# A change to a kernel

A Trainium2 kernel in raw Bass. Each change is traced through the code before it is run; then its result is given, and at the end why.

## The inputs

From the reference program:

~~~python
D_MODEL = 1024
BATCH = 1
SEQ = 256
DEPTH = 2
HEAD_DIM = 64
N_HEADS = D_MODEL // HEAD_DIM
SB_HEADS = N_HEADS // 2
NSA_HEADS = N_HEADS - SB_HEADS
NSA_KV_GROUPS = 2
FOX_HEADS = N_HEADS
CMP_LEN = 32
CMP_STRIDE = 16
SEL_LEN = 64
SEL_TOP = 16
WINDOW = 512
N_BRANCH = 3
Q_BLOCK = 128
ROPE_THETA = 500000.0
ROT_DIM = HEAD_DIM // 4
D_FF = 256 * ((8 * D_MODEL // 3 + 255) // 256)
CONV_WIDTH = 3
NORM_EPS = 1e-6
N_EVEN = (DEPTH + 1) // 2
N_ODD = DEPTH // 2
SB_W = SB_HEADS * HEAD_DIM
NSA_QW = NSA_HEADS * HEAD_DIM
NSA_KVW = NSA_KV_GROUPS * HEAD_DIM
EVEN_SPLITS = (SB_W, SB_W, SB_W, NSA_QW) + (NSA_KVW,) * 6 + (NSA_HEADS * N_BRANCH,)
EVEN_IN = sum(EVEN_SPLITS)
FOX_W = FOX_HEADS * HEAD_DIM
ODD_SPLITS = (FOX_W, FOX_W, FOX_W, FOX_HEADS)
ODD_IN = sum(ODD_SPLITS)
N_A_LAYERS = DEPTH // 2
N_B_LAYERS = DEPTH - N_A_LAYERS
D_FF_2 = 2816
A_HEADS = 8
A_KEY_DIM = 128
A_VAL_DIM = D_MODEL // A_HEADS
A_FORGET_DIM = A_HEADS * A_KEY_DIM
A_CHUNK = 64
B_GROUPS = 3
def setup_inputs(seed=0):
    out = dict(first_inputs(seed))
    for name, value in second_inputs(seed + 1).items():
        if name != "x":
            out[name + "_2"] = value
    return out
def setup_inputs(seed=0):
    import zlib
    import numpy as np
    out = dict(_drawn_inputs(seed))
    spreads = {}
    factors = {'ev_cmp_pos_k': 8.0, 'ffn_conv_b': 3.286, 'k_gain_2': 4.075, 'b_q_gain_2': 3.897}
    for name, (base, spread) in spreads.items():
        noise = np.random.default_rng([zlib.crc32(name.encode()), seed]).standard_normal(out[name].shape)
        drawn = base * np.exp(spread * noise) if base else spread * noise
        out[name] = jnp.asarray(drawn.astype(out[name].dtype))
    for name, factor in factors.items():
        out[name] = (out[name] * factor).astype(out[name].dtype)
    return out
~~~

## The kernel

This version passes the check below. Parts that the changes do not touch are left out, as marked.

~~~python
import math
from contextlib import ExitStack
import numpy as np
import concourse.bass as bass
from concourse import mybir
P = 128
T = 256
D = 1024
KT = D // P
DFF = 2816
CW = 256
NJ = DFF // CW
RING = 3
EPS = 1e-6
NEG = -1.0e30
DH = 64
N_CMP = 15
# ... lines 18 to 27 left out
GAIN_ROW = {"even": 0, "fox": 8, "conv0": 16, "conv1": 24, "final": 32, "kv": 40, "glu0": 48, "hgrn": 56,
# ... lines 29 to 105 left out
def build(nc, A, out, plan=PLAN):
    ctx = ExitStack()
    with ctx:
# ... lines 109 to 111 left out
        def sem(name):
            return ctx.enter_context(nc.semaphore(name))
# ... lines 114 to 116 left out
        lo = [sb(f"lo{i}", [P, 2048], F32R) for i in range(RING)]
# ... lines 118 to 127 left out
        eps_c, one_c = sb("eps_c", [P, 1]), sb("one_c", [P, 1])
# ... lines 129 to 131 left out
        bank = [ctx.enter_context(nc.psum_tensor(f"bank{i}", [P, 512], F32)) for i in range(8)]
        arena = sb("arena", [P, ARENA])
        top = [0]
        def take(*shape, at=None):
            n = int(np.prod(shape))
            o = top[0] if at is None else at
            top[0] = o + n
            assert top[0] <= ARENA, top[0]
            v = arena[:, o:o + n]
            if len(shape) == 2:
                return v.rearrange("p (a b) -> p a b", a=shape[0])
            if len(shape) == 3:
                return v.rearrange("p (a b c) -> p a b c", a=shape[0], b=shape[1])
            return v
# ... lines 146 to 167 left out
        chunk_mul = sem("chunk_mul")
# ... lines 169 to 276 left out
        def split_lo(eng, ns, n, it=0):
            eng.wait_ge(hi_ok, n + 1 + CHUNKS_TURN * it)
            w = words[n]
            ns.tensor_tensor(lo[n % RING][:, 0:w], ring[n % RING][:, 0:w], hi[n % RING][:, 0:w].bitcast(F32),
# ... lines 281 to 292 left out
        before = {plan[i + 1] if i + 1 < len(plan) else "end": plan[i] for i in range(len(plan))}
        def slot(n, width=CW, of=None):
            return (ring if of is None else of)[n % RING][:, 0:KT * width].rearrange("p (k n) -> p k n", k=KT)
        def product(out_, lh, ll, rh, rl, start, stop, **kw):
            nc.tensor.matmul(out_, lh, rh, start=start, stop=False, **kw)
            nc.tensor.matmul(out_, lh, rl, start=False, stop=False, **kw)
            return nc.tensor.matmul(out_, ll, rh, start=False, stop=stop, **kw)
        soft_sem = {k: sem("soft_" + k) for k in ("qk", "masked", "max", "exp", "rec", "p", "turned", "pt", "pv", "oh", "o")}
        soft_total = dict.fromkeys(soft_sem, 0)
        class Soft:
            def __init__(self, units, ns, late, att, pt, nm, rr, copies, held=(), woven=False):
                self.woven = woven
                self.units, self.ns, self.late, self.att, self.pt, self.nm, self.rr = units, ns, late, att, pt, nm, rr
# ... lines 306 to 316 stand in the diff
                        "rec": n + gates, "p": 2 * n, "turned": 2 * n * ns, "pt": 2 * n * ns,
                        "pv": n * ns, "oh": pairs - len(held), "o": pairs}
                self.base = {k: soft_total[k] for k in adds}
                for k, m in adds.items():
                    soft_total[k] += m
            def at(self, k, n):
                return soft_sem[k], self.base[k] + n
            def hook(self, where, eng_name, i, eng):
                if i in where[eng_name]:
                    where[eng_name][i](eng)
# ... lines 327 to 330 left out
        def soft_pe(pe, s):
            U, ns = len(s.units), s.ns
            def scores(i, g):
                un = s.units[i]
                cum = un.get("cum")
                one = cum is None
                w = i * ns + g
                if w >= 1:
                    pe.wait_ge(*s.at("masked", 2 * w - 1))
# ... lines 340 to 349 left out
            def turn(j, g):
                w = j * ns + g
                if g == 0 and j in s.turn_after:
                    pe.wait_ge(*s.turn_after[j])
                for e in range(2):
                    if g == 0:
                        pe.wait_ge(*s.at("p", 2 * j + e + 1))
                    if w >= 1:
                        pe.wait_ge(*s.at("pt", 2 * (w - 1) + e + 1))
# ... lines 359 to 361 left out
                    nc.tensor.transpose(B[:, T:384], a[:, P:T], ident[:, :]).then_inc(soft_sem["turned"], 1)
                if w >= 1:
                    pv(w - 1)
            def pv(w):
                u, g = divmod(w, ns)
                un = s.units[u]
                pe.wait_ge(*s.at("pt", 2 * w + 2))
                if un["first"] and g == 0 and un["pair"] >= 2:
                    pe.wait_ge(*s.at("o", un["pair"] - 1))
# ... lines 371 to 383 left out
            for i in range(U + s.lag):
                s.hook(s.before, "pe", i, pe)
                for g in range(ns):
                    if i < U:
                        if g == 0 and s.units[i].get("ready") is not None:
                            pe.wait_ge(*s.units[i]["ready"])
                        scores(i, g)
                    if (i, g) in s.step:
                        s.step[i, g](pe)
                    if i >= s.lag and (i not in s.exps_first or s.woven):
                        turn(i - s.lag, g)
                if i >= s.lag and i in s.exps_first and not s.woven:
                    for g in range(ns):
                        turn(i - s.lag, g)
                s.hook(s.after, "pe", i, pe)
            pv(U * ns - 1)
        def scaled(s, u, e):
            a, rr = s.att[u % s.nr][e], s.rr[:, 2 * (u % 4) + e, :]
            return [(a[:, :, c0:c1], a[:, :, c0:c1], rr[:, r:r + 1].unsqueeze(2).broadcast_to([P, s.ns, c1 - c0]))
                    for c0, c1, r in ((0, T, 3), (T, 384, 2))]
        def soft_pool(pool, s):
            for u in range(len(s.units)):
                pool.wait_ge(*s.at("rec", u + 1))
                for e in range(2):
                    for out, exps, r in scaled(s, u, e):
                        last = nc.gpsimd.tensor_tensor(out, exps, r, ALU.mult)
                    last.then_inc(soft_sem["p"], 1)
        def soft_dve(dve, s):
            U, ns = len(s.units), s.ns
            nrec = [0]
            def masks(i):
# ... lines 415 to 425 stand in the diff
                    for e in range(2):
                        nc.vector.tensor_tensor(a[e][:, g, :], soft_bank(w, e)[:, 0:384], un["subs"][e][g]["add"],
                                                ALU.add).then_inc(soft_sem["masked"], 1)
                if s.woven and i >= 1:
                    weights(i - 1)
                for e in range(2):
                    dve.wait_ge(*s.at("masked", 2 * ns * (i + 1) - 1 + e))
                    nm = s.nm[:, 2 * (i % 4) + e, :]
# ... lines 434 to 436 left out
            def rec_step(ins):
                ins.then_inc(soft_sem["rec"], 1)
                nrec[0] += 1
                dve.wait_ge(*s.at("rec", nrec[0]))
            def weights(u):
                un = s.units[u]
                both = s.rr[:, 2 * (u % 4):2 * (u % 4) + 2, :]
                dve.wait_ge(*s.at("exp", 2 * u + 2))
                rec_step(nc.vector.reciprocal(both[:, :, 2:4], both[:, :, 0:2]))
                if un.get("gate") is not None:
                    rec_step(nc.vector.tensor_tensor(both[:, :, 2:4], both[:, :, 2:4], un["gate"], ALU.mult))
                if not s.woven:
                    for e in range(2):
                        for out, exps, r in scaled(s, u, e):
                            last = nc.vector.tensor_tensor(out, exps, r, ALU.mult)
                        last.then_inc(soft_sem["p"], 1)
            def pair_low(u):
                if not s.units[u]["last"]:
                    return
                pair = s.units[u]["pair"]
                if pair < len(s.held):
                    dve.wait_ge(*s.at("pv", ns * (u + 1)))
                    nc.vector.tensor_copy(s.held[pair], soft_out(pair)).then_inc(soft_sem["o"], 1)
                    return
                dve.wait_ge(*s.at("oh", pair + 1 - len(s.held)))
                h, l, src = s.copies(pair, soft_out(pair))
                nc.vector.tensor_tensor(l, src, h.bitcast(F32), ALU.subtract).then_inc(soft_sem["o"], 1)
# ... lines 464 to 474 stand in the diff
                elif not s.late:
                    weights(i)
                s.hook(s.after, "dve", i, dve)
            for u in range(lows, U):
                pair_low(u)
        def soft_act(act, s):
            U, ns = len(s.units), s.ns
            def pair_out(u):
                un = s.units[u]
                if un["last"] and un["pair"] >= len(s.held):
# ... lines 485 to 492 stand in the diff
                    nc.scalar.activation(a[:, :, T:384], a[:, :, T:384], ACT.Exp, bias=nm[:, 0:1],
                                         accum_out=rr[:, 0:1]).then_inc(soft_sem["exp"], 1)
            def turned(j, parts=None):
                for g in range(ns) if parts is None else parts:
                    w = j * ns + g
                    for e in range(2):
                        act.wait_ge(*s.at("turned", 2 * w + e + 1))
                        if w >= 2:
                            act.wait_ge(*s.at("pv", w - 1))
                        nc.scalar.activation(s.pt[w % 2][e], bank[4 + e][:, 0:384], ACT.Copy).then_inc(soft_sem["pt"], 1)
            for i in range(U + s.lag):
# ... lines 504 to 519 stand in the diff
                    exps(u)
                if s.late:
                    s.hook(s.mid, "act", i, act)
                if j >= 0:
                    turned(j)
                if not s.late:
                    s.hook(s.mid, "act", i, act)
                if i not in s.exps_first and 0 <= u < U:
                    exps(u)
                if j >= 1:
                    pair_out(j - 1)
                s.hook(s.after, "act", i, act)
            pair_out(U - 1)
# ... lines 533 to 545 left out
        def pe_half(pe, n, B, mode, h, width=CW, first=None, tiles=None):
            if h == 0:
                wait_split(pe, n)
            wh, wl = slot(n, width, hi), slot(n, width, lo)
            for k in range(KT):
                if first is not None and h == 0 and k % 2 == 0:
                    pe.wait_ge(xg_new, first + k // 2 + 1)
                if tiles is not None and h == 0:
                    tiles(k)
                if mode == "fm":
                    m = min(P, width - h * P)
                    e = slice(h * P, h * P + m)
                    last = product(B[0:m, h * T:(h + 1) * T], wh[:, k, e], wl[:, k, e], xh[:, k, :], xl[:, k, :],
                                   k == 0, k == KT - 1)
                else:
                    tt = slice(h * P, (h + 1) * P)
                    last = product(B[:, h * CW:h * CW + width], xh[:, k, tt], xl[:, k, tt], wh[:, k, :], wl[:, k, :],
                                   k == 0, k == KT - 1)
            if h == 1 or (mode == "fm" and width <= P):
                last.then_inc(chunk_mul, 1)
# ... lines 566 to 568 left out
        def pe_part_of(pe, n, B, h, ks, tiles):
            if h == 0 and 0 in ks:
                wait_split(pe, n)
                nc.tensor.matmul(B[:, :], zero16[:, :], zero16[:, :].unsqueeze(1).broadcast_to([1, 4, P]), start=True,
                                 stop=False, skip_group_check=True)
            wh, wl = slot(n, CW, hi), slot(n, CW, lo)
            e = slice(h * P, (h + 1) * P)
            for k in ks:
                tiles(k)
                last = product(B[:, h * T:(h + 1) * T], wh[:, k, e], wl[:, k, e], xh[:, k, :], xl[:, k, :],
                               False, k == KT - 1, skip_group_check=True)
            if h == 1 and KT - 1 in ks:
                last.then_inc(chunk_mul, 1)
        def pe_residual(pe, b, n0, tiles):
            for i in range(4):
                pe_chunk(pe, n0 + i, bank[4 + i], "fm", tiles=tiles if i == 0 else None)
        def first_xg(b):
            return info[b]["prep"]["xg0"]
        def ff_in(pe, j, par, n, F, first, it=None):
            if first is None:
                pe.wait_ge(ff_read, 2 * (F + j))
            for h in range(2):
                wait_split(pe, n + h, it)
                wh, wl = slot(n + h, of=hi), slot(n + h, of=lo)
                B = bank[2 * par + h]
# ... lines 594 to 636 left out
        def dve_ff_step(dve, b, j, par, F, first, conv, it=None):
# ... lines 638 to 655 left out
            if conv is not None:
                layer, G = conv
                C = 3 * (G + j)
# ... lines 659 to 683 left out
        def act_ff_step(act, b, j, par, F, first, conv, it=None):
# ... lines 685 to 694 left out
            else:
                layer, G = conv
                act.wait_ge(ff_conv, 3 * (G + j) + 3)
                for e in range(2):
                    last = nc.scalar.activation(ff_s[:, par, e, :], ff_c[:, par, e, :], ACT.Silu,
                                                bias=convv[:, layer, bass.ds(2 * j + (3 * (DFF // P) + e), 1)])
# ... lines 701 to 724 left out
        def dve_prep(dve, b, scale):
# ... lines 726 to 733 left out
            for i in range(4):
                xs = x[:, 2 * i:2 * i + 2, :]
                if r["kind"] == "add":
# ... lines 737 to 741 left out
                    else:
                        nc.vector.scalar_tensor_tensor(xs, y, scale, xs, ALU.mult, ALU.add).then_inc(x_new, 1)
# ... lines 744 to 758 left out
            nc.vector.tensor_tensor(ssum[:, 0:4, :], sq[:, 0:4, :], sq[:, 4:8, :], ALU.add).then_inc(sum_step, 1)
            dve.wait_ge(sum_step, s0 + 1)
            nc.vector.tensor_tensor(ssum[:, 4:6, :], ssum[:, 0:2, :], ssum[:, 2:4, :], ALU.add).then_inc(sum_step, 1)
            dve.wait_ge(sum_step, s0 + 2)
            nc.vector.tensor_tensor(ssq[:, :], ssum[:, 4, :], ssum[:, 5, :], ALU.add).then_inc(ssq_new, 1)
            if b == FINAL:
                dve.wait_ge(fin_act, 8)
                nc.vector.tensor_tensor(fin_s[:, 0:4, :], fin_x2[:, 0:4, :], fin_x2[:, 4:8, :], ALU.add).then_inc(fin_dve, 1)
                dve.wait_ge(fin_dve, 1)
                nc.vector.tensor_tensor(fin_s[:, 4:6, :], fin_s[:, 0:2, :], fin_s[:, 2:4, :], ALU.add).then_inc(fin_dve, 1)
                dve.wait_ge(fin_dve, 2)
                nc.vector.tensor_tensor(fin_q, fin_s[:, 4, :], fin_s[:, 5, :], ALU.add).then_inc(fin_dve, 1)
        def dve_rs(dve, b):
# ... lines 772 to 788 left out
                nc.vector.reciprocal(std_c[:, :], fin_vc)
                nc.vector.reciprocal(std_b[:, :], fin_vb).then_inc(fin_dve, 1)
                dve.wait_ge(fin_dve, 7)
                nc.vector.tensor_tensor(rs_c[:, :], std_c[:, :], fin_rc, ALU.mult)
                nc.vector.tensor_tensor(rs_b[:, :], std_b[:, :], fin_rb, ALU.mult).then_inc(rs_new, 1)
                dve.wait_ge(rs_new, st)
                return
            nc.vector.reciprocal(rs_c[:, :], std_c[:, :])
# ... lines 797 to 803 stand in the diff
            r = info[b]["prep"]
            if outputs_in_xh(r):
                hi_until(act, r["y"][2][1] + 2 if b != "end" else total_chunks - 1)
            if b == "end":
                return
            if b == FINAL:
                act.wait_ge(vec_ok, 4)
            if info[b]["c0"] > 0:
                act.wait_ge(chunk_mul, info[b]["c0"] - (2 if r["kind"] == "add" and not outputs_in_xh(r) else 0))
            if b == plan[0]:
                hi_until(act, 0)
            for i in range(4):
                if r["kind"] != "regain":
                    act.wait_ge(x_new, r["x0"] + i + 1)
                for e in range(2):
                    t = 2 * i + e
                    last = nc.scalar.activation(xh[:, t, :], x[:, t, :], ACT.Copy, scale=gain_of(b, t))
# ... lines 821 to 826 left out
            if b == FINAL:
                for t in range(KT):
                    nc.scalar.activation(fin_x2[:, t, :], x[:, t, :], ACT.Square,
                                         scale=vecs[:, GAIN_ROW["final"] + t:GAIN_ROW["final"] + t + 1]).then_inc(fin_act, 1)
            act.wait_ge(stat_new, r["st"] + 1)
            nc.scalar.activation(std_c[:, :], bank[7][:, T:T + 2], ACT.Sqrt, bias=eps_c[:, :])
            nc.scalar.activation(std_b[:, :], bank[7][:, 0:T], ACT.Sqrt, bias=eps_c[:, :]).then_inc(std_new, 1)
            if b == FINAL:
                act.wait_ge(fin_dve, 6)
                nc.scalar.activation(fin_vc, fin_vc, ACT.Sqrt, bias=eps_c[:, :])
                nc.scalar.activation(fin_vb, fin_vb, ACT.Sqrt, bias=eps_c[:, :]).then_inc(fin_act, 1)
        def make_even():
# ... lines 839 to 852 left out
            RT = take(2, T)
# ... lines 854 to 857 left out
            pt = [[take(384) for _ in range(2)] for _ in range(2)]
            NM, RR = take(8, 2), take(8, 4)
# ... lines 860 to 863 left out
            consts, C, const_in = block_consts("even")
# ... lines 865 to 890 left out
            for p in range(4):
                g = p // 2
                for br in range(2):
                    un = {"pair": p, "first": br == 0, "last": br == 1, "gate": gates[:, 2 * p:2 * p + 2, :, 1 + br],
# ... lines 895 to 900 left out
            soft = Soft(units, 1, True, att, pt, NM, RR, lambda p, y: (xh[:, 4 + p, :], xl[:, 4 + p, :], y))
# ... lines 902 to 905 left out
            def pe_part(pe):
                for c in range(12):
# ... lines 908 to 914 left out
                    B = bank[c % 4]
# ... lines 916 to 953 left out
                def sb_scores(h):
                    pb = (h % 2) * DH
# ... lines 956 to 976 left out
                for i, h in enumerate(sb_heads):
                    pe.wait_ge(lk_ok, i + 1)
                    B, L = bank[h], LK[:, h, :]
# ... lines 980 to 985 left out
                for i, h in enumerate(sb_heads):
                    pb = (h % 2) * DH
# ... lines 988 to 994 left out
                for h in range(8):
                    pb = (h % 2) * DH
# ... lines 997 to 1011 left out
            def dve_part(dve):
# ... lines 1013 to 1016 left out
                for c in range(11):
# ... lines 1018 to 1021 left out
                    B = bank[c % 4][:, :].rearrange("p (e t) -> p e t", e=2)
# ... lines 1023 to 1069 left out
                bias = C["cmp_bias"][:, :].rearrange("p (t c) -> p t c", t=2).unsqueeze(1).broadcast_to([P, 4, 2, N_CMP])
# ... lines 1071 to 1073 left out
                def step(ins, n):
# ... lines 1075 to 1149 left out
        def make_fox():
            top[0] = 0
            Q, KF, V = take(8, T), take(8, T), take(2, D)
# ... lines 1153 to 1156 left out
            pt = [[take(384) for _ in range(2)] for _ in range(2)]
            NM, RR = take(8, 2), take(8, 4)
            consts, C, const_in = block_consts("fox")
# ... lines 1160 to 1172 left out
            N_HELD = 2
            HELD = take(N_HELD, T)
            held_h, held_l = sem("fx_held_h"), sem("fx_held_l")
            soft = Soft(units, 1, True, att, pt, NM, RR, lambda p, y: (xh[:, p, :], xl[:, p, :], y),
# ... lines 1177 to 1179 left out
            early = {0: 4, 1: 6, 2: 7, 3: 9, 4: 10, 5: 12}
            mid = {0: 5, 2: 8, 4: 11}
# ... lines 1182 to 1185 left out
            def dve_project(dve, c, B):
                g, m = group_of(c)
                dve.wait_ge(chunk_mul, n0 + c + 1)
                dst, scale = (Q, DH ** -0.5) if m == 0 else (KF, 1.0)
# ... lines 1190 to 1201 left out
            def pe_early(i):
                def run(pe):
                    if i % 2 == 0:
                        pe.wait_ge(pj_fm, 3 + i)
                        pe.wait_ge(pj_tm, 1 + i // 2)
                    if i in early:
                        pe.wait_ge(*of_chunk(early[i] - 1))
                        pe_project(pe, early[i])
                return run
            def pe_mid(i):
                def run(pe):
                    pe.wait_ge(*of_chunk(mid[i] - 1))
                    pe_project(pe, mid[i])
# ... lines 1215 to 1293 left out
        def make_hgrn():
            top[0] = 0
            FP, SG, KK, Q, GG = (take(8, T) for _ in range(5))
# ... lines 1297 to 1301 left out
            consts, C, const_in = block_consts("hgrn")
            mean_e = take(P)
            mean_ok = sem("hg_mean_ok")
# ... lines 1305 to 1320 left out
            def level_pe(pe, l):
# ... lines 1322 to 1327 left out
                for i, (kind, lv, t, hh) in enumerate(by_level[l]):
# ... lines 1329 to 1331 left out
                    B = bank[4 + g % 3]
# ... lines 1333 to 1343 left out
            def pe_part(pe):
                done = 0
# ... lines 1346 to 1373 left out
            def dve_part(dve):
                rs2 = rs_b[:, :].unsqueeze(1).broadcast_to([P, 2, T])
                nc.vector.memset(mean_e[:, :], 1.0 / P).then_inc(mean_ok, 1)
                def evac(c):
                    lo_until(dve, n0 + c + 2)
                    dve.wait_ge(chunk_mul, n0 + c + 1)
                    B = bank[c % 4][:, :].rearrange("p (e t) -> p e t", e=2)
# ... lines 1381 to 1417 left out
                def take_out(l):
                    for i, (kind, lv, t, hh) in enumerate(by_level[l]):
                        g = first_of[l] + i
                        dve.wait_ge(l_mm, g + 1)
                        B = bank[4 + g % 3][:, :].rearrange("p (h t) -> p h t", h=4)
                        hs = slice(4 * hh, 4 * hh + 4)
                        dst = SBt[:, hs, :] if t and kind != "cross" else SA[:, hs, 0:P]
                        m = C["level"][:, lv * P:(lv + 1) * P]
                        if kind == "diag":
                            ins = nc.vector.tensor_tensor(dst, B, m.unsqueeze(1).broadcast_to([P, 4, P]), ALU.mult)
                        elif kind == "cross":
                            ins = nc.vector.tensor_copy(SA[:, hs, P:T], B)
                        else:
                            ins = nc.vector.copy_predicated(dst, m.bitcast(U32).unsqueeze(1).broadcast_to([P, 4, P]), B)
                        ins.then_inc(l_s, 1)
# ... lines 1433 to 1460 left out
            def act_part(act):
# ... lines 1462 to 1501 left out
                for p in range(4):
                    act.wait_ge(o_rn, p + 1)
                    nc.scalar.activation(RN[:, 2 * p:2 * p + 2, :], RN[:, 2 * p:2 * p + 2, :], ACT.Exp,
                                         scale=-0.5).then_inc(o_rn, 1)
# ... lines 1506 to 1525 left out
        def make_head_norm(tag, dst, gain, tmp_sq, tmp_r, block_c, reverse=False):
            s = {k: sem(f"{tag}_{k}") for k in ("lin", "sqr", "mean", "log", "rec", "done")}
            n0, st = info[tag]["c0"], info[tag]["st"]
            consts, C, const_in = block_c
            def mean(pe, c):
                if c == 0:
                    pe.wait_ge(const_in, 16)
                pe.wait_ge(s["sqr"], c + 1)
                if c >= 2:
                    pe.wait_ge(s["log"], c - 1)
                nc.tensor.matmul(bank[4 + c % 2][:, :], C["block64"][:, :], tmp_sq[c % 2], start=True,
                                 stop=True).then_inc(s["mean"], 1)
# ... lines 1538 to 1552 left out
            def dve_part(dve):
                rs2 = rs_b[:, :].unsqueeze(1).broadcast_to([P, 2, T])
                for c in range(12):
                    lo_until(dve, n0 + c + 2)
                    dve.wait_ge(chunk_mul, n0 + c + 1)
                    B = bank[c % 4][:, :].rearrange("p (e t) -> p e t", e=2)
# ... lines 1559 to 1585 left out
        rel_rows = nc.dram_tensor("rel_rows", (16, 3 * 384), F32, kind="Internal").ap() if "kv" in plan else None
        rel_sent = sem("rel_sent") if "kv" in plan else None
        def make_kv():
# ... lines 1589 to 1591 left out
            consts, C, const_in = block_consts("kv")
            n0 = info["kv"]["c0"]
            lin, sqr, mean_ok, log_ok, rec_ok, done = (sem("kv_" + k) for k in ("lin", "sqr", "mean", "log", "rec", "done"))
            small_in, rel_mm, rel_ok, v_ok = sem("kv_small_in"), sem("kv_rel_mm"), sem("kv_rel_ok"), sem("kv_v")
            def pe_part(pe):
                for c in range(24):
# ... lines 1598 to 1600 left out
                    def mean():
                        if k == 0:
                            pe.wait_ge(const_in, 16)
                        pe.wait_ge(sqr, k + 1)
                        if k >= 2:
                            pe.wait_ge(log_ok, k - 1)
                        nc.tensor.matmul(bank[4 + k % 2][:, :], C["block64"][:, :], tmp_sq[k % 2], start=True,
                                         stop=True).then_inc(mean_ok, 1)
                    early = value and k > 0
# ... lines 1610 to 1628 left out
                pe.wait_ge(log_ok, 12)
                pe.wait_ge(rel_ok, 3)
            def dve_part(dve):
                rs2 = rs_b[:, :].unsqueeze(1).broadcast_to([P, 2, T])
                for k in range(12):
# ... lines 1634 to 1639 left out
                    dve.wait_ge(rec_ok, k + 1)
                    gain = vecs[:, ROW_KG + k // 4:ROW_KG + k // 4 + 1]
                    nc.vector.scalar_tensor_tensor(two, two, gain, tmp_r[k % 2], ALU.mult, ALU.mult).then_inc(done, 1)
                    if 6 <= k < 9:
# ... lines 1644 to 1646 left out
                        nc.vector.tensor_tensor(RV[0:16, g, :], bank[6 + g % 2][0:16, 0:384], RM[0:16, g, :],
                                                ALU.add).then_inc(rel_ok, 1)
                lo_until(dve, n0 + 25)
            def act_part(act):
                act.dma_start(consts, A["consts_kv"]).then_inc(const_in, 16)
# ... lines 1652 to 1655 left out
                for k in range(12):
                    hi_until(act, n0 + 2 * k + 2)
                    act.wait_ge(lin, k + 1)
                    if k >= 2:
                        act.wait_ge(mean_ok, k - 1)
                    nc.scalar.activation(tmp_sq[k % 2], DK[:, 2 * k:2 * k + 2, :], ACT.Square).then_inc(sqr, 1)
                    hi_until(act, n0 + 2 * k + 3)
                    act.wait_ge(mean_ok, k + 1)
                    if k >= 2:
                        act.wait_ge(done, k - 1)
                    nc.scalar.activation(tmp_r[k % 2], bank[4 + k % 2][:, :].rearrange("p (e t) -> p e t", e=2),
                                         ACT.Ln, bias=eps_c[:, :]).then_inc(log_ok, 1)
                    act.wait_ge(log_ok, k + 1)
                    nc.scalar.activation(tmp_r[k % 2], tmp_r[k % 2], ACT.Exp, scale=-0.5).then_inc(rec_ok, 1)
                    act.wait_ge(chunk_mul, n0 + 2 * k + 2)
                    for t in range(2):
                        last = nc.scalar.activation(DV[:, t, k * CW:(k + 1) * CW],
                                                    bank[(2 * k + 1) % 4][:, t * CW:(t + 1) * CW], ACT.Copy, scale=rs_c[:, t:t + 1])
                    last.then_inc(v_ok, 1)
                    if k == 9:
                        act.wait_ge(rel_ok, 3)
                        act.dma_start(rel_rows.rearrange("h (g u) -> h g u", g=3), RV[0:16, :, :]).then_inc(rel_sent, 16)
                act.wait_ge(rel_sent, 16)
            return {"pe": pe_part, "dve": dve_part, "act": act_part}
        def make_dilated():
            top[0] = F0
            DQ = take(2, 6, T)
            RT = [take(2, T) for _ in range(3)]
# ... lines 1684 to 1694 stand in the diff
                return turned_round(h)[:, 0], turned_round(l)[:, 0], y3.rearrange("p e (a b) -> p e a b", a=2)[:, 0]
# ... lines 1696 to 1735 stand in the diff
                for h in range(2):
                    half(c, h)(pe)
            def take_out(dve, c):
                lo_until(dve, n0 + c + 2)
                dve.wait_ge(chunk_mul, n0 + c + 1)
                if c >= 6:
                    dve.wait_ge(*soft.at("qk", 3 * (2 * (c // 3) - 2)))
                d2, B, r2 = (turned_round(queries(c)),
                             *(v.rearrange("p e (a b) -> p e a b", a=2) for v in (
                                 bank_of(c)[:, :].rearrange("p (e t) -> p e t", e=2),
# ... lines 1746 to 1754 stand in the diff
                if c >= 3:
# ... lines 1756 to 1792 stand in the diff
                dve.wait_ge(held_h, 1)
                nc.vector.tensor_tensor(turned_round(xl[:, 0:N_HELD, :]),
                                        DK[:, 0:N_HELD, :].rearrange("p e (a b) -> p e a b", a=2),
                                        turned_round(xh[:, 0:N_HELD, :]).bitcast(F32), ALU.subtract).then_inc(held_l, 1)
            def held_high(act):
                act.wait_ge(*soft.at("o", N_HELD))
# ... lines 1799 to 1837 stand in the diff
                pe_stats(pe, "dilated")
# ... lines 1839 to 1849 stand in the diff
                for c in range(4):
                    take_out(dve, c)
                norms(dve, 0)
                soft_dve(dve, soft)
            def act_part(act):
                act.dma_start(consts, A["consts_dilated"]).then_inc(const_in, 16)
# ... lines 1856 to 1861 stand in the diff
            return {"pe": pe_part, "dve": dve_part, "act": act_part, "sp": sp_part, "pool": lambda pool: soft_pool(pool, soft)}
        makers = {"even": make_even, "fox": make_fox, "hgrn": make_hgrn, "kv": make_kv, "dilated": make_dilated}
        parts = {b: makers[b]() for b in plan if b in makers}
        block = ctx.enter_context(nc.Block())
        @block.sync
        def _(sp):
            sp.dma_start(ident[:, :], A["ident"]).then_inc(first_in, 16)
            sp.dma_start(vec_in[0:VEC_ROWS, 0, :], A["vec_rows"]).then_inc(first_in, 16)
            for l in range(2):
                sp.dma_start(vec_in[0:CONV_ROWS, 1 + l, :], A["conv_rows"][l]).then_inc(first_in, 16)
            sp.dma_start(x_rows, A["x"].rearrange("(a p) d -> p a d", p=P)).then_inc(x_tok, 16)
            def free(n, it=None):
                if it is not None or n >= RING:
                    wait_split(sp, n - RING, it)
            def load(n, w, c, it=None):
                free(n, it)
                src = w[bass.ds(c * P, P), :] if it is not None else w[c * P:(c + 1) * P, :]
                sp.dma_start(ring[n % RING][:, :], src).then_inc(chunk_in[n % RING], 16)
            def load_narrow(n, w, width):
                free(n)
                sp.dma_start(ring[n % RING][:, 0:KT * width], w).then_inc(chunk_in[n % RING], 16)
# ... lines 1883 to 1907 left out
            sp.wait_ge(out_sent, 16 * 2)
        @block.scalar
        def _(act):
# ... lines 1911 to 1928 left out
        def _(pool):
# ... lines 1930 to 1945 left out
        def _(pe):
# ... lines 1947 to 1974 left out
        def _(dve):
# ... lines 1976 to 2047 left out
~~~

## The check

Each version is built for the chip and then run in the instruction-level simulator with its race detector on. The run must end, and the outputs must be finite and agree with the reference within bounds. A version can fail by a data race, a semaphore race, a deadlock, NaN or inf, wrong values, a read of memory that it has not written, or a refusal by the build. The simulator fills memory that was never written with NaN and refuses most reads of bytes that still belong to an earlier tile. The race detector takes semaphore waits and drains, with what follows from them, as order. Queue order serves between TensorE's matmuls and transposes, except in the row-tile case below; on another engine it does not order a compute instruction's write after an earlier compute instruction's read, whatever the distance. It also counts as data races, when nothing orders them, two engines on one PSUM bank and 32-partition quadrant, reads included; two matmuls from different row tiles of one tiling mode into one bank and quadrant; and two Pool instructions in which different Q7 cores both read or both write the same 16 partitions, the cores being counted from each operand's start partition. A wait on an engine's compute instruction covers its earlier compute instructions. Most reads of SBUF or PSUM bytes last written under another tensor's name are refused, padding included.

## Change 1, to the kernel above

~~~diff
--- before.py
+++ after.py
@@ -306,11 +306,11 @@
                 self.lag = 2 if late else 1
                 self.copies, self.held = copies, held
                 self.nr = len(att)
-                self.filled = set()
                 self.before = {"pe": {}, "dve": {}, "act": {}}
                 self.mid = {"pe": {}, "dve": {}, "act": {}}
                 self.after = {"pe": {}, "dve": {}, "act": {}}
                 self.turn_after, self.step, self.exps_first = {}, {}, set(range(len(units) + 1))
+                self.part, self.before_exps = {}, {}
                 n, pairs = len(units), 1 + max(un["pair"] for un in units)
                 gates = sum(un.get("gate") is not None for un in units)
                 adds = {"qk": n * ns, "masked": 2 * n * ns, "max": 2 * n, "exp": 2 * n,
@@ -415,11 +415,11 @@
                 un = s.units[i]
                 if i >= s.nr and not s.woven:
                     dve.wait_ge(*s.at("turned", 2 * ns * (i - s.nr + 1)))
-                if un.get("wait") is not None:
-                    dve.wait_ge(*un["wait"])
                 a = s.att[i % s.nr]
                 for g in range(ns):
                     w = i * ns + g
+                    if un.get("wait") is not None:
+                        dve.wait_ge(*un["wait"][g])
                     dve.wait_ge(*s.at("qk", w + 1))
                     if i >= s.nr and s.woven:
                         dve.wait_ge(*s.at("turned", 2 * (w - s.nr * ns) + 2))
@@ -464,11 +464,14 @@
             lows = 0
             for i in range(U + (1 if s.late else 0)):
                 s.hook(s.before, "dve", i, dve)
-                if i - s.lag - 2 >= 0:
+                if i - s.lag - 2 >= 0 and not s.woven:
                     pair_low(lows)
                     lows += 1
                 if i < U:
                     masks(i)
+                    if s.woven and i >= s.lag + 1:
+                        pair_low(lows)
+                        lows += 1
                 s.hook(s.mid, "dve", i, dve)
                 if s.late and i >= 1 and (not s.woven or i == U):
                     weights(i - 1)
@@ -485,8 +488,8 @@
                     act.wait_ge(*s.at("pv", ns * (u + 1)))
                     h, _, src = s.copies(un["pair"], soft_out(un["pair"]))
                     nc.scalar.activation(h, src, ACT.Copy).then_inc(soft_sem["oh"], 1)
-            def exps(u, heads=(0, 1)):
-                for e in heads:
+            def exps(u):
+                for e in range(2):
                     act.wait_ge(*s.at("max", 2 * u + e + 1))
                     a, nm, rr = s.att[u % s.nr][e], s.nm[:, 2 * (u % 4) + e, :], s.rr[:, 2 * (u % 4) + e, :]
                     nc.scalar.activation(a[:, :, 0:T], a[:, :, 0:T], ACT.Exp, bias=nm[:, 1:2], accum_out=rr[:, 1:2])
@@ -504,16 +507,16 @@
                 s.hook(s.before, "act", i, act)
                 u, j = (i - 1 if s.late else i), i - s.lag
                 if s.woven:
-                    early = ns - 1 if i in s.filled else ns
-                    if j >= 0:
-                        turned(j, range(early))
+                    for g in range(ns):
+                        s.hook({"act": s.part}, "act", (i, g), act)
+                        if j >= 0:
+                            turned(j, (g,))
+                    if j >= 1:
+                        pair_out(j - 1)
+                    s.hook({"act": s.before_exps}, "act", i, act)
                     if i < U:
                         exps(i)
-                    if j >= 0:
-                        turned(j, range(early, ns))
                     s.hook(s.mid, "act", i, act)
-                    if j >= 1:
-                        pair_out(j - 1)
                     s.hook(s.after, "act", i, act)
                     continue
                 if i in s.exps_first and 0 <= u < U:
@@ -797,7 +800,7 @@
             nc.vector.reciprocal(rs_b[:, :], std_b[:, :]).then_inc(rs_new, 1)
             dve.wait_ge(rs_new, st)
         def y_bank_of(b, i):
-            return bank[i if before.get(b) == "dilated" else 4 + i]
+            return bank[(3, 0, 1, 2)[i] if before.get(b) == "dilated" else 4 + i]
         def outputs_in_xh(r):
             return r["kind"] == "add" and r["y"][0][0] == "c"
         def act_prep(act, b):
@@ -1684,11 +1687,11 @@
             consts, const_in = convv[:, :, :].rearrange("p l c -> p (l c)")[:, 0:P], sem("dilated_const_in")
             att = [[take(3, 384) for _ in range(2)] for _ in range(2)]
             pt = [[take(384) for _ in range(2)] for _ in range(2)]
-            REL = [take(3, 384) for _ in range(2)]
+            REL = take(6, 384)
             NM, RR, QG = take(8, 2), take(8, 4), take(3)
             n0, st = info["dilated"]["c0"], info["dilated"]["st"]
             lin, sqr, mean_ok, log_ok, rec_ok, done = (sem("dl_" + k) for k in ("lin", "sqr", "mean", "log", "rec", "done"))
-            rel_in, qg_ok = sem("dl_rel_in"), sem("dl_qg")
+            rel_in, qg_ok = [sem(f"dl_rel_in{g}") for g in range(3)], sem("dl_qg")
             held_h, held_l = sem("dl_held_h"), sem("dl_held_l")
             def copies(p, y):
                 h, l, y3 = xh[:, p:p + 1, :], xl[:, p:p + 1, :], y.unsqueeze(1)
@@ -1696,40 +1699,34 @@
             units = []
             for p in range(8):
                 units.append({"pair": p, "first": True, "last": True,
-                              "ready": (done, 3 * (p // 2) + 3), "wait": (rel_in, 64 * (p + 1)),
+                              "ready": (done, 3 * (p // 2) + 3), "wait": [(rel_in[g], 32 * (p + 1)) for g in range(3)],
                               "subs": [[{"q": DQ[pb:pb + DH, p // 2 % 2, 2 * g + p % 2, :], "k": DK[pb:pb + DH, 8 * g + p, :],
                                          "v": [DV[:, t, g * D + (2 * p + e) * DH:g * D + (2 * p + e + 1) * DH]
                                                for t in range(2)],
-                                         "add": REL[e][:, g, :]} for g in range(3)] for e, pb in enumerate((0, DH))]})
+                                         "add": REL[:, 2 * g + e, :]} for g in range(3)] for e, pb in enumerate((0, DH))]})
             N_HELD = 2
             soft = Soft(units, 3, True, att, pt, NM, RR, copies, [DK[:, p, :] for p in range(N_HELD)], True)
-            inside = {0: 5, 1: 6, 2: 8, 3: 9, 4: 11}
-            behind = {1: 7, 3: 10}
-            normed = {0: 1, 2: 2, 4: 3}
-            order = (2, 0, 1)
+            at_end = {0: (5,), 1: (6, 7), 2: (8,), 3: (9, 10), 4: (11,)}
+            normed = {1: 1, 3: 2, 5: 3}
             def bank_of(c):
                 return bank[(0, 1, 2, 3, 6)[c] if c < 5 else 3]
             def mean_bank(c):
                 hg, g = divmod(c, 3)
-                return bank[(4, 5, 3 if hg else 7)[g]]
+                return bank[3 if hg else (4, 5, 7)[g]]
             def queries(c):
                 hg, g = divmod(c, 3)
                 return DQ[:, hg % 2, 2 * g:2 * g + 2, :]
-            def means(pe, hg):
-                if hg == 0:
-                    pe.wait_ge(const_in, 16)
-                pe.wait_ge(sqr, 3 * hg + 3)
-                if hg >= 2:
-                    pe.wait_ge(*soft.at("pt", 12 * (hg - 1) - 6))
-                for g in order:
-                    nc.tensor.matmul(mean_bank(3 * hg + g)[:, :], consts, RT[g], start=True,
-                                     stop=True).then_inc(mean_ok, 1)
+            def mean(pe, c):
+                pe.wait_ge(sqr, c + 1)
+                if c >= 3 and c % 3:
+                    pe.wait_ge(log_ok, c)
+                nc.tensor.matmul(mean_bank(c)[:, :], consts, RT[c % 3], start=True, stop=True).then_inc(mean_ok, 1)
             def half(c, h):
                 def run(pe):
                     if h == 0 and c >= 5:
                         pe.wait_ge(lin, c if c > 5 else 4)
                         if c in (6, 9):
-                            pe.wait_ge(log_ok, c - 2)
+                            pe.wait_ge(log_ok, c)
                     pe_half(pe, n0 + c, bank_of(c), "fm", h, first=first_xg("dilated") if c == 0 else None)
                 return run
             def project(pe, c):
@@ -1746,9 +1743,9 @@
                                  rs_b[:, :].unsqueeze(1).broadcast_to([P, 2, T]))))
                 nc.vector.tensor_tensor(d2, B, r2, ALU.mult).then_inc(lin, 1)
             def norms(dve, hg):
-                for i, g in enumerate(order):
+                for g in range(3):
                     q2 = queries(3 * hg + g)
-                    dve.wait_ge(rec_ok, 3 * hg + i + 1)
+                    dve.wait_ge(rec_ok, 3 * hg + g + 1)
                     nc.vector.scalar_tensor_tensor(q2, q2, QG[:, g:g + 1], RT[g], ALU.mult, ALU.mult).then_inc(done, 1)
             def squares(act, c):
                 act.wait_ge(lin, c + 1)
@@ -1756,37 +1753,38 @@
                     act.wait_ge(done, 3 * (c // 3))
                 nc.scalar.activation(RT[c % 3], queries(c), ACT.Square).then_inc(sqr, 1)
                 hi_until(act, n0 + c + 3)
+            def log_of(act, c):
+                act.wait_ge(mean_ok, c + 1)
+                nc.scalar.activation(RT[c % 3], mean_bank(c)[:, :].rearrange("p (e t) -> p e t", e=2), ACT.Ln,
+                                     bias=eps_c[:, :]).then_inc(log_ok, 1)
             def roots(act, hg):
-                for i, g in enumerate(order):
-                    act.wait_ge(mean_ok, 3 * hg + i + 1)
-                    nc.scalar.activation(RT[g], mean_bank(3 * hg + g)[:, :].rearrange("p (e t) -> p e t", e=2), ACT.Ln,
-                                         bias=eps_c[:, :]).then_inc(log_ok, 1)
-                for i, g in enumerate(order):
-                    act.wait_ge(log_ok, 3 * hg + i + 1)
-                    nc.scalar.activation(RT[g], RT[g], ACT.Exp, scale=-0.5).then_inc(rec_ok, 1)
+                for c in range(3 * hg, 3 * hg + 3):
+                    act.wait_ge(log_ok, c + 1)
+                    nc.scalar.activation(RT[c % 3], RT[c % 3], ACT.Exp, scale=-0.5).then_inc(rec_ok, 1)
             def biases_in(sp, p):
-                if p >= 1:
-                    sp.wait_ge(*soft.at("masked", 6 * p))
-                else:
+                if p == 0:
                     sp.wait_ge(rel_sent, 16)
                     sp.wait_ge(lin, 1)
-                for e in range(2):
+                for g in range(3):
+                    if p >= 1:
+                        sp.wait_ge(*soft.at("masked", 6 * (p - 1) + 2 * g + 2))
                     for lo, n, u0 in ((0, T, 0), (T, P, P)):
-                        src = bass.AP(tensor=rel_rows.tensor, offset=(2 * p + e) * 1152 + u0, ap=[[1, P], [384, 3], [1, n]])
-                        sp.dma_start(REL[e][:, :, lo:lo + n], src).then_inc(rel_in, 16)
-            def sp_after(c):
-                return {4: [0], 9: [1], 10: [2], 12: [3], 13: [4], 15: [5, 6, 7]}.get(c, [])
+                        src = bass.AP(tensor=rel_rows.tensor, offset=2 * p * 1152 + 384 * g + u0, ap=[[1, P], [1152, 2], [1, n]])
+                        sp.dma_start(REL[:, 2 * g:2 * g + 2, lo:lo + n], src).then_inc(rel_in[g], 16)
             def sp_part(sp, c):
-                for p in sp_after(c):
+                for p in {4: [0], 9: [1], 10: [2], 12: [3], 13: [4], 15: [5, 6, 7]}.get(c, []):
                     biases_in(sp, p)
             def dve_mid(i):
                 def run(dve):
-                    if i - 1 in normed:
-                        norms(dve, normed[i - 1])
-                    if i == 0:
-                        take_out(dve, 4)
-                    if i in inside:
-                        take_out(dve, inside[i])
+                    if i in normed:
+                        norms(dve, normed[i])
+                    for c in ((4,) if i == 0 else ()) + at_end.get(i, ()):
+                        take_out(dve, c)
+                return run
+            def act_mid(i):
+                def run(act):
+                    for c in ((4,) if i == 0 else ()) + at_end[i]:
+                        squares(act, c)
                 return run
             def held_low(dve):
                 lo_until(dve, n0 + 14)
@@ -1799,39 +1797,34 @@
                 act.wait_ge(chunk_mul, n0 + 12)
                 nc.scalar.activation(turned_round(xh[:, 0:N_HELD, :]), DK[:, 0:N_HELD, :].rearrange(
                     "p e (a b) -> p e a b", a=2), ACT.Copy).then_inc(held_h, 1)
-            def out_ready(pe):
-                return lambda k: pe.wait_ge(*soft.at("o", k + 1)) if k >= N_HELD else pe.wait_ge(held_l, 1)
-            def out_first(pe):
-                pe.wait_ge(*soft.at("masked", 48))
-                for c in (0, 1):
-                    for h in range(2):
-                        pe_part_of(pe, n0 + 12 + c, bank[c], h, range(6), out_ready(pe))
-            def out_third(ks):
+            def out_part(c, h, ks):
                 def run(pe):
-                    pe_part_of(pe, n0 + 14, bank[2], 0, ks, out_ready(pe))
+                    if 0 < c and h == 0 and 0 in ks:
+                        pe.wait_ge(*soft.at("masked", 48))
+                    pe_part_of(pe, n0 + 12 + c, bank[(3, 0, 1, 2)[c]], h, ks, lambda k: (
+                        pe.wait_ge(*soft.at("o", k + 1)) if k >= N_HELD else pe.wait_ge(held_l, 1)))
                 return run
-            def out_rest(pe):
-                for k in (6, 7):
-                    for c in (0, 1):
-                        for h in range(2):
-                            pe_part_of(pe, n0 + 12 + c, bank[c], h, (k,), out_ready(pe))
-                pe_part_of(pe, n0 + 14, bank[2], 0, (6, 7), out_ready(pe))
-                pe_part_of(pe, n0 + 14, bank[2], 1, range(8), out_ready(pe))
-                pe_half(pe, n0 + 15, bank[3], "fm", 0)
-                pe_half(pe, n0 + 15, bank[3], "fm", 1)
-            soft.turn_after = {max(j - 1, 0): (log_ok, 3 * hg + 3) for j, hg in normed.items()}
-            soft.filled = set(inside)
-            soft.step = ({(i, 2): lambda pe, c=c: project(pe, c) for i, c in inside.items()}
-                         | {(9, 1): out_third(range(3)), (9, 2): out_third(range(3, 6))})
-            soft.after["pe"] = ({i: lambda pe, c=c: project(pe, c) for i, c in behind.items()}
-                                | {i: lambda pe, hg=hg: means(pe, hg) for i, hg in normed.items()} | {8: out_first})
+            def out_parts(*parts):
+                def run(pe):
+                    for part in parts:
+                        out_part(*part)(pe)
+                return run
+            def end_of(i):
+                def run(pe):
+                    for c in at_end[i]:
+                        project(pe, c)
+                return run
+            first_two = [(c, h) for c in range(2) for h in range(2)]
+            soft.step = ({(i, g): lambda pe, c=3 * hg + g: mean(pe, c) for i, hg in normed.items() for g in range(3)}
+                         | {(9, 1): out_part(2, 0, range(3)), (9, 2): out_part(2, 0, range(3, 6))})
+            soft.after["pe"] = ({i: end_of(i) for i in at_end}
+                                | {7: out_parts(*[(c, h, range(4)) for c, h in first_two], *[(c, h, (4,)) for c, h in first_two]),
+                                   8: out_parts(*[(c, h, (5,)) for c, h in first_two])})
             soft.mid["dve"] = {i: dve_mid(i) for i in range(6)}
-            soft.after["dve"] = {i: lambda dve, c=c: take_out(dve, c) for i, c in behind.items()}
             soft.before["dve"] = {6: held_low}
-            soft.mid["act"] = {i: lambda act, c=c: squares(act, c) for i, c in inside.items()}
-            soft.mid["act"][0] = lambda act: (squares(act, 4), squares(act, 5))
-            soft.after["act"] = ({i: lambda act, c=c: squares(act, c) for i, c in behind.items()}
-                                 | {i: lambda act, hg=hg: roots(act, hg) for i, hg in normed.items()})
+            soft.part = {(i, g): lambda act, c=3 * hg + g: log_of(act, c) for i, hg in normed.items() for g in range(3)}
+            soft.before_exps = {i: lambda act, hg=hg: roots(act, hg) for i, hg in normed.items()}
+            soft.mid["act"] = {i: act_mid(i) for i in at_end}
             soft.before["act"] = {6: held_high}
             def pe_part(pe):
                 project(pe, 0)
@@ -1839,11 +1832,15 @@
                 for c in (1, 2):
                     project(pe, c)
                 half(3, 0)(pe)
-                means(pe, 0)
+                pe.wait_ge(const_in, 16)
+                for c in range(3):
+                    mean(pe, c)
                 half(3, 1)(pe)
                 project(pe, 4)
                 soft_pe(pe, soft)
-                out_rest(pe)
+                out_parts(*[(c, h, (k,)) for k in (6, 7) for c, h in first_two], (2, 0, (6, 7)), (2, 1, range(8)))(pe)
+                for h in range(2):
+                    pe_half(pe, n0 + 15, bank[2], "fm", h)
             def dve_part(dve):
                 nc.vector.tensor_scalar(QG[:, :], vecs[:, ROW_QG:ROW_QG + 3], DH ** -0.5, None, ALU.mult).then_inc(qg_ok, 1)
                 dve.wait_ge(qg_ok, 1)
@@ -1856,6 +1853,8 @@
                 act.wait_ge(rs_new, st)
                 for c in range(3):
                     squares(act, c)
+                for c in range(3):
+                    log_of(act, c)
                 roots(act, 0)
                 squares(act, 3)
                 soft_act(act, soft)
~~~

### Trace

1. The diff in order.
- Soft: `filled` goes; `part` and `before_exps` dicts are added.
- masks: `un["wait"]` becomes one wait per group g.
- DVE loop: woven `pair_low` moves behind `masks(i)`.
- `exps` loses `heads`.
- The woven ACT loop runs a `part` hook before each `turned` group, then `pair_out`, `before_exps`, `exps` and mid.
- `y_bank_of` after dilated becomes banks 3,0,1,2.
- REL becomes one `take(6, 384)`, and `rel_in` becomes three semaphores.
- `at_end`, `normed`, `mean_bank`, `mean`, `log_of`, `roots` and `norms` replace `inside`, `behind`, `order` and `means`. They touch banks 3, 4, 5, 7 and RT[0..2], with `sqr`, `mean_ok`, `log_ok`, `rec_ok`, `done`.
- `biases_in` issues its DMAs per group.
- Output products go to banks 3,0,1,2 in new parts.
- The opening of `pe_part` and `act_part` uses single means and logs.

2. REL and `rel_in`. Size: two times 3·384 before and 6·384 now, both 2304 words. `REL[:, 2g+e, :]` is read by unit p group g. The source offset 2p·1152 + 384g + u0 with steps [1,128],[1152,2],[1,n] gives head 2p+e, group g. The largest index in a row is 127+255 = 382 with u0=0, and 128+127+127 = 382 with u0=128, inside 384. Two DMAs of 16 give 32 per p on `rel_in[g]`, and the wait is 32(p+1). For p=0 the wait is 32, for p=3 it is 128, for p=7 it is 256.

3. Could a later DMA fill an earlier count, against which the Trainium skill's DMA page warns? The DMA of p waits `masked` 6(p-1)+2g+2, which is the add of unit p-1, group g, e=1. DVE passed its wait on 32p before that add. For p=1, g=0 this is masked 2. The overwrite of REL is ordered after its readers by the same wait, so both doubts close.

4. Bias loads against weight loads. p=1 follows load 9, which needs split 6. DVE mid 0 runs `take_out` 4 and 5 with `lo_until` n0+6 and n0+7, before `masks(1)`. p=2 follows load 10 and mid 1 reaches `lo_until` n0+9. p=3 follows load 12 and mid 2 reaches n0+10. p=5..7 follow load 15 and mid 4 reaches n0+13. Each group's masked wait concerns an earlier unit. No cycle shows in the printed lines.

5. Opening. `pe.wait_ge(const_in, 16)` remains. `mean(0..2)` wait sqr 1, 2, 3 and write banks 4, 5, 7. ACT runs `squares` 0..2 behind `rs_new`, hence after the statistics in bank 7 were read. `log_of(0..2)` then `roots(0)` use log_ok 1..3 and rec_ok 1..3. `squares(3)` makes sqr 4. No fault appears in this part.

6. Trip i=0. PE: scores(0, 0..2), no turns because lag is 2, then `end_of(0)` runs `project(5)`. `bank_of(5)` is `bank[3]`. `half(5,0)` waits `lin` 4, the evacuation of chunk 3. The last product of `project(5)` increments `chunk_mul` to n0+6. DVE: `masks(0)` with masked 1..6, then `dve_mid(0)` runs `take_out(4)` and `take_out(5)`. The latter waits chunk_mul n0+6 and reads bank 3 into queries(5), giving lin 6. ACT: exps(0), then squares 4 and 5, which bring sqr to 5 and 6.

7. Trip i=1 on PE. `scores(1,0)` has w=3 and waits masked 5; the hidden neighbouring lines are for the score banks. Unit 1 is ready at `done` 3, from `norms(0)` before `soft_dve`. Then `step[1,0]` runs `mean(pe, 3)`. Its lines are `pe.wait_ge(sqr, c + 1)`, i.e. sqr 4, and `if c >= 3 and c % 3`, false for c=3. The matmul writes `mean_bank(3)`, which is `bank[3 if hg else ...]` = bank 3, all 512 columns, start=True.

8. Does anything order that write after `take_out(5)` has read bank 3? Sqr 4 comes from `squares(3)`, which waits lin 4 and was issued before `soft_act`. It says nothing about lin 6. Masked 5 belongs to unit 0 and is reached before DVE mid 0; even masked 6 would be. Done 3 is earlier still. `wait_split` for chunk 5 is met in `lo_until` calls of take_out 3 or 4. `turn` first runs at i=2. The removed `means(pe, 1)` waited `sqr` 3·1+3 = 6, and squares(5) waits lin 6, so the removed wait held the order.

9. Queue order on PE places mean(3) after project(5), yet the reader is DVE. After chunk_mul n0+6 DVE starts the read while PE needs only scores(1,0) and then the mean. The two are unordered in the same bank and all quadrants. The Trainium skill's PSUM page states that a TensorE write and a VectorE read of one bank and quadrant together raise a collision. No semaphore in the printed code covers it.

10. A second site: hg=2, i=3. `end_of(2)` projects chunk 8 into bank 3; DVE reads it in `take_out(8)` at mid 2, lin 9. `step[3,0]` is mean(6), waiting sqr 7 only, from squares(6) at mid 1. Masked 17 for w=9 comes from masks(2), before mid 2. The same gap stands. hg=3: at_end 4 projects 11 and mean(9) at (5,0) waits sqr 10, squares(9) at mid 3; again lin 12 is uncovered.

11. mean(4) waits log_ok 4 and mean(5) log_ok 5, so reads of bank 3 by `log_of` are ordered there. project(6) waits lin 6 and log_ok 6, which orders mean(5)'s reader. ACT at i=1 runs log_of(3..5), then roots(1), then exps(1); DVE mid 1 waits rec_ok 4..6. No cycle forms.

12. Outputs. Chunk 12 goes to bank 3 after unit 7, past mean(11) whose log is behind `done` and the later units. Chunks 13..14 in banks 0, 1 wait masked 48, the last mask. Chunk 15 goes to bank 2, which `y_bank_of` matches. No earlier failure is seen there.

13. Weighing. The bias and output changes close by their counts. The write of `mean(3)` into bank 3 beside DVE's read of chunk 5 is unordered on every schedule and comes first; the wrong numbers it could bring would be a consequence. The forecast is a data race on PSUM bank 3.

Verdict before the run: it fails with a data race (chance of passing: 5 in 100).

### Result

The version failed with a data race.

~~~text
PsumBankConflict: PSUM bank conflict (core 0): DVE READ(bank3) and the earlier PE WRITE(bank3) both use PSUM bank 3, partitions 0-31, and nothing orders them: the earlier instruction is PE instruction #12687 and engine DVE is only synchronized with PE instructions through #12682.
Prior Instruction I-12480 :  PE Matmult wait:S[dl_sqr]>=4 out=[dt.float32@bank3_set:[[512, 128], [1, 512]]] in=[dt.float32@arena_set+15360:[[25396, 128], [1, 512]], dt.float32@convv_set:[[176, 128], [1, 128]]] start_tensor_calc=True stop_tensor_calc=True tile_size=(128, 128) tile_position=(0, 0)  update:S[dl_mean]++1
Current Instruction I-16306 : DVE TensorTensor wait:S[chunk_mul]>=248 out=[dt.float32@arena_set+14975:[[25396, 128], [128, 4], [-1, 128]]] in=[dt.float32@bank3_set:[[512, 128], [1, 512]], dt.float32@rs_b_set:[[256, 128], [0, 2], [1, 256]]] op=AluOpType.mult  update:S[dl_lin]++1
~~~

## Trying a fix

Steps 7 to 10 found this fault. PE I-12480, waiting dl_sqr>=4 and writing bank3, is `mean(pe, 3)`; DVE I-16306, waiting chunk_mul>=248 and updating dl_lin, is `take_out(5)`. Means 6 and 9 repeat it. Each needs `lin` c + 3.

~~~diff
--- before.py
+++ after.py
@@ -1719,6 +1719,6 @@
             def mean(pe, c):
                 pe.wait_ge(sqr, c + 1)
-                if c >= 3 and c % 3:
-                    pe.wait_ge(log_ok, c)
+                if c >= 3:
+                    pe.wait_ge(*((log_ok, c) if c % 3 else (lin, c + 3)))
                 nc.tensor.matmul(mean_bank(c)[:, :], consts, RT[c % 3], start=True, stop=True).then_inc(mean_ok, 1)
             def half(c, h):
~~~

`lin` 6, 9 and 12 come from `take_out` 5, 8 and 11, the last readers of bank 3 before means 3, 6 and 9. Those evacuations stand in DVE mids 0, 2 and 4 and need only projections that PE issued a trip earlier, so no new cycle appears. `project` 6 and 9 still wait for the logs. The remaining risk is a second fault in the rearranged outputs or in left-out bank assignments, which the first one hid. Chance of passing: 85 in 100.

The patched version passed the check.

The run confirms that `lin` 6, 9 and 12 close the race at means 3, 6 and 9 without a deadlock; the patched version was not run on a chip. The patch cures the fault and keeps the single means. PE, with what stands behind each of those means in its queue, now waits there for the evacuation. Of "need only projections": `take_out` 5, 8 and 11 also wait in `lo_until`, and 8 and 11 for `qk` 6 and 12.

## Why change 1 failed

The deciding rule, from the check and the Trainium skill's PSUM page, is that two engines may not use one PSUM bank and quadrant without order; PE queue order says nothing of DVE's read. Before the change `means` waited `sqr` 3·hg + 3, and the last of those squares waits for the `lin` of the last evacuation. The change also moved means 3, 6 and 9 from bank 4 to bank 3, by the new `mean_bank`.

A chip would be exposed too: the PSUM page gives `PSUM_COLLISION` and wrong data for overlapping accesses, and `start=True` could overwrite chunk 5 before it is read.

The trace in hindsight. The forecast of the trace was right. Steps 7 and 8 decided it and hold. Step 10's further sites, `mean(6)` at sqr 7 and `mean(9)` at sqr 10, were not reached by the failing run; the patched version waits `lin` 9 and 12 there. Its pass settles in the simulator the doubts on the per-group `rel_in` counts, the weight-load order and the output banks. Step 7 left open the hidden lines of `scores`, which it took to concern the score banks; the failing run shows that no wait there ordered the mean after the read of chunk 5.

To carry over. When a batched step behind one wait is split into per-item steps with smaller counts, or moved to another buffer, check whether the old, larger count also kept a shared buffer, such as a PSUM bank, free of an earlier reader, and recount it for the first item, whose extra wait may be skipped.
